# A change to a kernel

A Trainium2 kernel in raw Bass. Each change is traced through the code before it is run; then its result is given, and at the end why.

## The inputs

From the reference program:

~~~python
D_MODEL = 1024
BATCH = 1
SEQ = 512
DEPTH = 2
DEC_BATCH = 1
DEC_SEQ = 32
PAST_LEN = 256
CHUNK = 64
QBLK = 128
RBLK = 16
N_AB = (DEPTH + 1) // 2
N_CD = DEPTH // 2
A_HEADS = 4
A_DK = 128
A_DV = 128
B_HEADS = 4
B_DK = 64
B_DV = 128
B_GATE_RANK = 16
B_GATE_NORM = 16.0
C_HEADS = 8
C_HD = 64
D_HEADS = 8
D_KV_HEADS = 2
D_HD = 64
IDX_HEADS = 4
IDX_DIM = 64
IDX_TOPK_MAX = 256
IDX_SCALE = (IDX_DIM ** -0.5) * (IDX_HEADS ** -0.5)
FFN_HIDDEN = ((8 * D_MODEL // 3 + 255) // 256) * 256
AB_SIZES = (A_HEADS * A_DK, A_HEADS * A_DK, A_HEADS * A_DV, A_HEADS * A_DV,
            B_HEADS * B_DK, B_HEADS * B_DK, B_HEADS * B_DV, B_HEADS * B_DV, B_GATE_RANK)
AB_IN = sum(AB_SIZES)
AB_MIX = A_HEADS * A_DV + B_HEADS * B_DV
CD_SIZES = (C_HEADS * C_HD, C_HEADS * C_HD, C_HEADS * C_HD, C_HEADS,
            D_HEADS * D_HD, D_KV_HEADS * D_HD, D_KV_HEADS * D_HD, IDX_HEADS * IDX_DIM, IDX_DIM, IDX_HEADS)
CD_IN = sum(CD_SIZES)
F32 = jnp.float32
def setup_inputs(seed: int = 0) -> dict:
    key = jax.random.key(seed)
    ks = iter(jax.random.split(key, 32))
    def nrm(shape, scale=1.0, offset=0.0):
        return offset + scale * jax.random.normal(next(ks), shape, dtype=F32)
    return {
        'x_prompt': nrm((BATCH, SEQ, D_MODEL)),
        'x_sample': nrm((DEC_BATCH, DEC_SEQ, D_MODEL)),
        'state_hgrn': nrm((N_AB, DEC_BATCH, A_HEADS, A_DK, A_DV), 0.5),
        'state_gla': nrm((N_AB, DEC_BATCH, B_HEADS, B_DK, B_DV), 1.0),
        'cache_fox_k': nrm((N_CD, DEC_BATCH, PAST_LEN, C_HEADS, C_HD)),
        'cache_fox_v': nrm((N_CD, DEC_BATCH, PAST_LEN, C_HEADS, C_HD)),
        'cache_fox_logf': jax.nn.log_sigmoid(nrm((N_CD, DEC_BATCH, PAST_LEN, C_HEADS), 0.5, 2.0)),
        'cache_dsa_k': nrm((N_CD, DEC_BATCH, PAST_LEN, D_KV_HEADS, D_HD)),
        'cache_dsa_v': nrm((N_CD, DEC_BATCH, PAST_LEN, D_KV_HEADS, D_HD)),
        'cache_dsa_ik': nrm((N_CD, DEC_BATCH, PAST_LEN, IDX_DIM)),
        'norm_mix': nrm((DEPTH, D_MODEL), 0.05, 1.0),
        'norm_ffn': nrm((DEPTH, D_MODEL), 0.05, 1.0),
        'norm_final': nrm((D_MODEL,), 0.05, 1.0),
        'ab_w_in': nrm((N_AB, D_MODEL, AB_IN), D_MODEL ** -0.5),
        'ab_w_out': nrm((N_AB, AB_MIX, D_MODEL), AB_MIX ** -0.5),
        'hgrn_lb_logits': nrm((N_AB + 1, A_HEADS * A_DK), 0.5),
        'hgrn_gnorm': nrm((N_AB, A_DV), 0.05, 1.0),
        'gla_w_gk': nrm((N_AB, B_GATE_RANK, B_HEADS * B_DK), B_GATE_RANK ** -0.5),
        'gla_b_gk': nrm((N_AB, B_HEADS * B_DK), 0.1),
        'gla_gnorm': nrm((N_AB, B_DV), 0.05, 1.0),
        'cd_w_in': nrm((N_CD, D_MODEL, CD_IN), D_MODEL ** -0.5),
        'cd_w_out': nrm((N_CD, CD_MIX, D_MODEL), CD_MIX ** -0.5),
        'fox_f_bias': nrm((N_CD, C_HEADS), 0.1, 2.0),
        'ffn_w_in': nrm((DEPTH, D_MODEL, 2 * FFN_HIDDEN), D_MODEL ** -0.5),
        'ffn_w_out': nrm((DEPTH, FFN_HIDDEN, D_MODEL), FFN_HIDDEN ** -0.5),
    }
def setup_inputs(seed=0):
    import zlib
    import numpy as np
    out = dict(_drawn_inputs(seed))
    spreads = {}
    factors = {}
    for name, (base, spread) in spreads.items():
        noise = np.random.default_rng([zlib.crc32(name.encode()), seed]).standard_normal(out[name].shape)
        drawn = base * np.exp(spread * noise) if base else spread * noise
        out[name] = __import__('jax').numpy.asarray(drawn.astype(out[name].dtype))
    for name, factor in factors.items():
        out[name] = (out[name] * factor).astype(out[name].dtype)
    return out
~~~

## The kernel

This version passes the check below. Parts that the changes do not touch are left out, as marked.

~~~python
from contextlib import ExitStack
import concourse.bass as bass
from concourse import mybir
ALU = mybir.AluOpType
ACT = mybir.ActivationFunctionType
F32 = mybir.dt.float32
F32R = mybir.dt.float32r
BF16 = mybir.dt.bfloat16
U32 = mybir.dt.uint32
AX_X = mybir.AxisListType.X
P = 128
SLOTS = 4
LEAD = 2
# ... lines 14 to 23 left out
def build(nc, I, O):
    D = I["x_prompt"].shape[2]
    TP = I["x_prompt"].shape[1]
    TS = I["x_sample"].shape[1]
    T = TP + TS
    KT = D // P
    NT = TP // P
    HALF = T // 2
# ... lines 32 to 40 left out
    BLK = 32
    MID = BLK // 2 - 1
    NB = TP // BLK
    CHUNK = 64
    KS = PAST + TS
    TOPP = min(256, TP // 4)
    TOPS = min(256, KS // 4)
# ... lines 48 to 80 left out
    NU = len(units)
# ... lines 82 to 110 left out
        for e, c0 in enumerate([AG + i * P] if kind == "a" else [BG + 2 * i * P, BG + (2 * i + 1) * P]):
            unit_chunk(c_gates[u], c0)
            order.append(("turn", u, e))
    C_O0 = len(plan)
# ... lines 115 to 168 left out
    at_f1 = order.index(C_F[1])
    order[at_f1:at_f1] = [("o1", m) for m in range(KT)]
    order.insert(order.index(C_M1), "norm")
    jof = {key: j for j, key in enumerate(order)}
    for c0 in (0, C_BV, C_M1, C_CV):
        for c in range(c0 + 1, c0 + 4):
            jof[c] = jof[c0]
    with ExitStack() as ctx:
# ... lines 177 to 186 left out
        oh, ol = sb("o_hi", [P, KT, T], F32R), sb("o_lo", [P, KT, T], F32R)
        raw = sb("w_raw", [P, SLOTS, EW])
        wh, wl = sb("w_hi", [P, SLOTS, EW], F32R), sb("w_lo", [P, SLOTS, EW], F32R)
        idx2 = nc.alloc_sbuf_tensor_at("idx2", [P, TP], F32, offset=o_at + 4 * 4 * T)
        rest_sb = oh[0:TS, 0, 0:512]
        rows2 = ol[:, KT - 1, 0:KT * 2 * TS].rearrange("p (k t) -> p k t", k=KT)
# ... lines 193 to 199 left out
        arena = sb("arena", [P, AR])
        ps = ctx.enter_context(nc.psum_tensor("ps", [P, 8, 512], F32))
        used = [0]
        def area(n):
            used[0] += n
            assert used[0] <= AR, used[0]
            return arena[:, used[0] - n:used[0]]
        raw_landed = [sem(f"raw_landed{s}") for s in range(SLOTS)]
# ... lines 208 to 220 left out
        o_hi, o_lo = sem("o_hi"), sem("o_lo")
# ... lines 222 to 247 left out
        rcol = small[:, 44:44 + NT + 1]
        x_out = arena[:, 6000:6000 + KT * T].rearrange("p (k t) -> p k t", k=KT)
        y_sb = arena[:, 0:(NT + 1) * D].rearrange("p (i d) -> p i d", i=NT + 1)
# ... lines 251 to 259 stand in the diff
            return pair_free[jof[c] % 2]
        def wait_freed(eng, c, it=0):
            eng.wait_ge(frees(c), jof[c] // 2 + 1 + 2 * it)
        token_tiles = ((P, 0, NT), (TS, NT, NT + 1))
        b_last = 2 * (jof[C_END - 1] % 2)
# ... lines 265 to 277 left out
        rst = area((NB + 1) * ADV).rearrange("p (n v) -> p n v", n=NB + 1)
# ... lines 279 to 287 left out
        tail_, ee = small[:, 33:33 + NB + 1], small[:, 50:50 + NB + 1]
# ... lines 289 to 293 left out
        r_kt, r_ktm, r_att, r_attm, r_w, r_r, r_intra, r_o, r_ors, r_tm, r_ot, m0_out = (sem(n) for n in (
# ... lines 295 to 302 left out
        heads_before, UD, UA = ([sum(n[kind] for kind, _ in units[:u]) for u in range(NU + 1)]
# ... lines 304 to 306 left out
        NW = 5
# ... lines 308 to 359 left out
        s_m1in, s_m1c, c_turned, c_out, m1_out = (sem(n) for n in ("m1_in", "m1_const", "cache_turned", "cache_taken", "m1_out"))
# ... lines 361 to 379 left out
        ring = [2 * (jof[C_CQ[1]] % 2), 2 * (jof[C_CQ[1]] % 2) + 1, 4, 5, 2 * (jof[C_CV] % 2), 2 * (jof[C_CV] % 2) + 1]
        FILL = C_CQ[2:4] + [C_DQ[0], C_DK] + C_DQ[1:4]
        NF = 2 * len(FILL)
        KEYS_AT = [0, 1, 2, 3, 4, 9, 10]
        BEFORE_AT = [14, 15, 16, 17, 18, 19, 20, 21, 22, 23, 24]
        AFTER_AT = [13, 15, 17, 19, 22]
        assert len(BEFORE_AT + AFTER_AT) == 2 * KT and FILL == list(range(FILL[0], C_O1))
# ... lines 387 to 389 left out
        hi_at = {2 * j: FILL[j] + SLOTS for j in range(len(FILL))}
        for j in range(4):
            hi_at[[s for s in range(2 * NS) if 4 * j + 3 in pieces(s, 0) + pieces(s, 1)][0]] = C_O1D + j
        assert len(hi_at) == 11 and [hi_at[s] for s in sorted(hi_at)] == list(range(FILL[0] + SLOTS, C_F[1]))
# ... lines 394 to 398 left out
        def _(sp):
            def load(c, it=0, at=None):
                if c >= SLOTS or not isinstance(it, int):
                    sp.wait_ge(lo_done, c - SLOTS + 1 + 4 * it)
                for parts, shape, sub, src in plan[c]:
                    v = raw[parts, c % SLOTS, 0:shape[0] * shape[1]].rearrange("p (k n) -> p k n", k=shape[0])
                    v = v[:, sub, :] if isinstance(sub, slice) else v[:, sub[0], sub[1]]
                    sp.dma_start(v, src if at is None else at).then_inc(raw_landed[c % SLOTS], 16)
            def ffn_part(l, cb, itp, r0, n):
                with sp.Fori(0, n // 2) as i:
                    for k in range(4):
                        load(cb + k, itp + i, w_f1[l][:, :, bass.ds((i * 2 + k // 2 + r0) * P + (k % 2) * FH, P)])
                with sp.Fori(0, 2) as i:
                    for k in range(4):
                        load(cb + 2 * n + k, itp + i, w_f2[l][:, bass.ds(r0, n), bass.ds((i * 4 + k) * P, P)])
            def ffn(l):
                with sp.Fori(0, 2) as part:
                    ffn_part(l, C_F[l], part * 6, part * PART, PART)
                ffn_part(l, C_F[l] + 48, 0, 2 * PART, FT - 2 * PART)
            for i in range(NT):
                sp.dma_start(x_in[:, i, :], I["x_prompt"][0, i * P:(i + 1) * P, :]).then_inc(x_landed[i], 16)
            sp.dma_start(xs_in, I["x_sample"][0]).then_inc(x_landed[NT], 16)
            for c in range(SLOTS):
                load(c)
            sp.dma_start(s0h, I["state_hgrn"][0, 0].rearrange("h k v -> k h v")).then_inc(s_m0in, 16)
            for e in range(2):
                sp.dma_start(s0g[e * BDK:(e + 1) * BDK], I["state_gla"][0, 0].rearrange("(i e) k v -> e k i v", e=2)[e]).then_inc(s_m0in, 16)
            sp.dma_start(wgk[:, :], I["gla_w_gk"][0]).then_inc(s_m0in, 16)
            for c in range(SLOTS, C_F[0]):
                load(c)
            sp.wait_ge(m0_out, 16 * N_M0_OUT)
            for dst, name in ((ck_raw, "fox_k"), (cvc, "fox_v"), (dk_raw, "dsa_k"), (dvc, "dsa_v")):
                sp.dma_start(dst, I["cache_" + name][0, 0].rearrange("(i p) h n -> p i (h n)", p=P)).then_inc(s_m1in, 16)
            for e in range(2):
                sp.dma_start(ik_raw[:, :, e * IDX:(e + 1) * IDX], I["cache_dsa_ik"][0, 0].rearrange("(i p) n -> p i n", p=P)).then_inc(s_m1in, 16)
            sp.dma_start(lf_raw, I["cache_fox_logf"][0, 0].rearrange("(i p) n -> p i n", p=P)).then_inc(s_m1in, 16)
            sp.dma_start(fb, I["fox_f_bias"][0:1, :].broadcast_to([P, CH])).then_inc(s_m1in, 16)
            ffn(0)
# ... lines 437 to 439 left out
            for i in range(NT + 1):
                if i in (1, 3):
                    sp.wait_ge(y_scaled, i // 2 + 1)
                else:
                    sp.wait_ge(y_ready, i // 2 + 1)
                dst = O["y_prompt"][0, i * P:(i + 1) * P, :] if i < NT else O["y_sample"][0]
                sp.dma_start(dst, y_sb[0:P if i < NT else TS, i, :]).then_inc(s_out, 16)
            sp.wait_ge(s_out, 16 * (NT + 1))
            sp.wait_ge(m0_out, 16 * N_M0_OUT)
            sp.wait_ge(m1_out, 16 * 12)
        @block.gpsimd
        def _(pool):
            ch = Chain(pool, pool_s)
            def attention():
                lo_after = {min(2 * s + 5, 2 * NX - 1): [c] for s, c in hi_at.items()}
                lo_after[3] = [C_DQ[0], C_DK]
                for x in range(2 * NX):
# ... lines 457 to 461 left out
                    for c in lo_after.get(x, []):
# ... lines 463 to 471 left out
            def lo(c, it=0):
                pool.wait_ge(hi_done, c + 1 + 4 * it)
                s = c % SLOTS
# ... lines 475 to 510 left out
            for c in range(C_M1, C_DQ[0]):
                lo(c)
                if c - LEAD in C_CK + C_CQ[0:2]:
                    k = c - LEAD
                    tile = kT[:, C_CK.index(k), :] if k in C_CK else qT[:, C_CQ.index(k), :]
# ... lines 516 to 520 left out
        def _(act):
            ch = Chain(act, act_s)
            def hi(c, it=0):
                if isinstance(it, int) and c >= C_END:
                    return
                s = c % SLOTS
                act.wait_ge(raw_landed[s], landed[c] + 16 * it)
                if c >= SLOTS:
                    wait_done(act, c - SLOTS, it)
                act.activation(wh[:, s, :], raw[:, s, :], ACT.Copy).then_inc(hi_done, 1)
            def first_x():
# ... lines 532 to 539 left out
                for k in range(KT):
# ... lines 541 to 543 left out
                    act.activation(oh[:, k, :], xT[:, k, :], ACT.Copy, scale=pc("mix0", k)).then_inc(raw_hi, 1)
# ... lines 545 to 595 left out
            def ffn_part(l, cb, itp, hx, n, last=False):
                with act.Fori(0, n // 2) as i:
                    it = itp + i
                    for k in range(4):
                        hi(cb + k + LEAD, it)
                        if k % 2 == 0:
                            wait_freed(act, cb + k, it)
                            act.activation(fsig[:, k // 2, :], fg[:, k // 2, :], ACT.Sigmoid).then_inc(f_sig, 1)
                        else:
                            wait_freed(act, cb + k, it)
# ... lines 606 to 621 left out
            hp = [SLOTS + LEAD + 2]
            def ahead(c):
                while hp[0] <= c + LEAD:
                    hi(hp[0])
                    hp[0] += 1
# ... lines 627 to 641 left out
            def decays(u):
# ... lines 643 to 646 left out
                act.activation(tx[:, u % 2, :], tail_[:, NB - 1:NB + 1], ACT.Exp, scale=scale).then_inc(u_act, 1)
# ... lines 648 to 655 left out
            def out_gate(u, e):
                c = c_gates[u][e]
                ahead(c)
                act.activation(small[:, 111:112], eps_c, ACT.Sigmoid)
                act.wait_ge(o_lo, heads_before[u])
                wait_done(act, c)
                act.activation(two(gate[:, e, :]), pair(c), ACT.Sigmoid).then_inc(gate_sig, 1)
            def turned_keys(u):
                act.wait_ge(r_kt, u + 1)
                if u > 0:
                    act.wait_ge(r_w, NW * u)
# ... lines 667 to 670 left out
            def states(u):
                kind, i, hs, s0 = unit(u)
                act.wait_ge(state_final, 2 * (u + 1))
                for ko, kz, vc, hd in hs:
                    for out, n in (("p_", NB - 1), ("s_", NB)):
                        dst = O[out + "hgrn"][0, 0, hd] if kind == "a" else O[out + "gla"][0, 0, hd - AH]
                        act.dma_start(dst, rst[ko:ko + kz, n, :]).then_inc(m0_out, 16)
            def head_out(u, e):
                h = heads_before[u] + e
                act.wait_ge(r_o, h + 1)
                if h > 0:
                    act.wait_ge(r_ors, h)
                ob = obank(e)
                for t in range(NT):
                    ins = act.activation(osq[:, t * P:(t + 1) * P], ps[:, ob, t * P:(t + 1) * P], ACT.Square, accum_out=rss[e][:, t:t + 1])
                ch.link(ins)
                ch.link(act.activation(osq[0:TS, 0:P], ps[0:TS, ob + 1, 0:P], ACT.Square, accum_out=rss[e][0:TS, NT:NT + 1]))
                for m, i0, i1 in token_tiles:
                    r = rss[e][0:m, i0:i1]
                    ins = act.activation(r, r, ACT.Sqrt, bias=eps_c[0:m], scale=1.0 / ADV)
                ins.then_inc(r_ors, 1)
            def head_hi(u, e):
                h = heads_before[u] + e
                wait_freed(act, ("turn", u, e))
                act.activation(oh[:, unit(u)[2][e][3], :], osb, ACT.Copy).then_inc(o_hi, 1)
            def copy_rest(c0, N):
                act.activation(rest_sb[:, 0:N], ps[TS:2 * TS, 2 * (jof[c0] % 2), 0:N], ACT.Copy).then_inc(rest_copied, 1)
            def wait_rest(c0):
                act.wait_ge(rest_added, SECTIONS.index(c0) + 1)
            def wait_tile(c0, i):
                if i == NT - 1:
                    wait_done(act, c0 + 3)
                else:
                    act.wait_ge(tile_done, NT * TM.index(c0) + i + 2)
            def take_rest(c0, N):
                act.wait_ge(tile_done, NT * TM.index(c0) + 1)
                copy_rest(c0, N)
            def take_values(c0, v0, rows=None):
                for c in range(c0, c0 + 4):
                    ahead(c)
                def sample_row():
                    act.activation(val[0:TS, NT, v0:v0 + 512], ps[0:TS, 2 * (jof[c0] % 2), :], ACT.Copy,
# ... lines 713 to 726 left out
            jl = 2 * (jof[C_LR] % 2)
            act.activation(two(lrT), ps[0:RANK, jl:jl + 2, 0:HALF], ACT.Copy).then_inc(frees(C_LR), 1)
# ... lines 729 to 738 left out
            for u in range(NU):
                turned_keys(u)
                if u > 0:
                    head_hi(u - 1, last(u - 1))
                if u + 1 < NU:
# ... lines 744 to 762 stand in the diff
                ahead(c)
                wait_done(act, c)
                act.activation(dst.rearrange("p (h t) -> p h t", h=2), pair(c), ACT.Copy, scale=scale).then_inc(frees(c), 1)
# ... lines 766 to 780 left out
            def attention():
# ... lines 782 to 804 left out
                def outputs(x):
                    dsa, t = OUT[pairs_end.index(x)]
                    act.wait_ge(at_v, x + 1)
                    b = ps[:, 6, :]
                    if t is not None:
                        act.activation(oh[:, 4 * dsa + t, 0:TP], b, ACT.Copy).then_inc(at_h, 1)
                        return
                    for e in range(2):
                        r = slice(e * HD, (e + 1) * HD)
                        bv = b[r, 0:2 * P].rearrange("p (t e n) -> p t e n", t=4, e=2)[:, :, e, :]
                        ins = act.activation(oh[r, 4 * dsa:4 * dsa + 4, TP:T], bv, ACT.Copy)
                    ins.then_inc(at_h, 1)
                def take_key(i):
                    if i == 0:
                        act.wait_ge(m1_out, 16 * 6)
                    elif i == NT + 1:
                        act.wait_ge(m1_out, 16 * 10)
                    act.wait_ge(k_turned, i + 1)
                    if i <= NT:
                        m = P if i < NT else TS
                        ins = act.activation(k_out[0:m, i, :], ps[0:m, 7, :], ACT.Copy)
                    elif i == NT + 1:
                        ins = act.activation(k_out[:, 0:NT, 0:P], ps[:, 7, :].rearrange("p (i n) -> p i n", i=NT), ACT.Copy)
                    else:
                        ins = act.activation(k_out[0:TS, NT, 0:P], ps[0:TS, 7, 0:P], ACT.Copy)
                    ins.then_inc(k_taken, 1)
                exps(0)
                exps(1)
                ahead(C_DQ[0] - LEAD)
                exps(2)
# ... lines 835 to 844 stand in the diff
                        exps(2 * s + 4)
                        exps(2 * s + 5)
                    if s in hi_at:
                        hi(hi_at[s])
# ... lines 849 to 852 left out
                    elif s == KEYS_AT[NT]:
                        act.wait_ge(k_taken, NT + 1)
                        out_tm("fox_k", k_out)
                    elif s == KEYS_AT[NT + 2]:
# ... lines 857 to 859 left out
            hp[0] = C_M1 + LEAD
            for c in range(C_M1, C_M1 + 4):
                ahead(c)
            rms(2, 2 * (jof["norm"] % 2))
            take_rest(C_M1, TBW)
            for i in range(NT + 1):
                m, b = (P, 4 + i) if i < NT else (TS, 2 * (jof[C_M1] % 2))
# ... lines 867 to 872 left out
            ahead(C_CK[0])
# ... lines 874 to 900 left out
            ahead(C_CQ[1])
            relus(3)
            take(C_CQ[1], qT[:, 1], 1.0 / 8.0)
            for c in range(C_CV, C_CV + 4):
                ahead(c)
# ... lines 906 to 908 left out
            for i in range(NT + 1):
                m, b = (P, 4 + i) if i < NT else (TS, 2 * (jof[C_CV] % 2))
# ... lines 911 to 917 left out
            for m in range(KT):
                if m in (3, 5):
                    hi(C_F[1] + (m - 3) // 2)
# ... lines 921 to 931 left out
        def _(pe):
            PASSES = ((wh, 0), (wh, 1), (wl, 0))
            def wait_pair(j, jx=0):
                if j >= 2 or not isinstance(jx, int):
                    pe.wait_ge(pair_free[j % 2], j // 2 + jx)
# ... lines 937 to 944 stand in the diff
                        ready(k)
                    for a, (w, x) in enumerate(PASSES):
                        for h in range(2):
                            mm = pe.matmul(ps[0:M, b + h, 0:HALF], w[:, s, k * M:(k + 1) * M],
                                           xs[x][:, k, h * HALF:(h + 1) * HALF],
                                           start=(begin and k == ks[0] and a == 0), stop=(end and k == ks[-1] and a == 2))
                if end:
                    mm.then_inc(chunk_done, 1)
# ... lines 953 to 974 left out
            def first_section():
                bank_free = [(xc_act, 1), (xc_dve, 1), (xc_act, 2), (xc_dve, 2), (xc_dve, 4)]
                def product(q, kk, a, i):
                    k, (w, x) = 2 * q + kk, PASSES[a]
                    out = ps[:, 4 + i, :] if i < NT else ps[0:TS, 2 * (jof[0] % 2), :]
                    return pe.matmul(out, (oh, ol)[x][:, k, i * P:min(T, (i + 1) * P)], w[:, q, kk * 512:(kk + 1) * 512],
# ... lines 981 to 1007 left out
            def norm(n, b=6):
                pe.wait_ge(s_acc, (KT - 1) * (n + 1))
                if n < 4:
                    for h in range(2):
                        mm = pe.matmul(ps[:, b + h, 0:HALF], ones[:, :], acc[:, h * HALF:(h + 1) * HALF], start=True, stop=True)
                if n in (0, 2, 4):
                    for i in range(NT + 1):
                        m = P if i < NT else TS
                        mm = pe.matmul(ps[0:m, b, HALF + i:HALF + i + 1], acc[:, i * P:i * P + m], ones[:, 0:1],
# ... lines 1017 to 1033 left out
            def ffn_part(l, cb, itp, hx, n, first=False, last=False):
                xr = xready(1 + 2 * l)
                if first:
                    job(cb, (xh, xl), itp, ready=xr)
                    norm(1 + 2 * l)
                    for k in range(1, 4):
                        job(cb + k, (xh, xl), itp, ready=xr)
                with pe.Fori(int(first), n // 2) as i:
                    for k in range(4):
                        job(cb + k, (xh, xl), itp + i, ready=xr)
                if last and l == 0:
                    turn_caches()
                with pe.Fori(0, 2) as i:
                    for k in range(4):
                        job(cb + 2 * n + k, (oh, ol), itp + i, n=n, ready=lambda k: pe.wait_ge(f_lo, FT * l + hx + k + 1))
# ... lines 1049 to 1052 left out
            def half_job(n):
# ... lines 1054 to 1056 left out
                if n:
                    pe.wait_ge(fill_free, n)
                    taken = sum(a < n - 1 for a in KEYS_AT)
# ... lines 1060 to 1063 left out
                for k in range(KT):
                    for a, (w, x) in enumerate(PASSES):
                        mm = pe.matmul(ps[:, 7, 0:HALF], w[:, c % SLOTS, k * P:(k + 1) * P], (xh, xl)[x][:, k, h * HALF:(h + 1) * HALF],
                                       start=(k == 0 and a == 0), stop=(k == KT - 1 and a == 2))
                mm.then_inc(chunk_done if h else fill_done, 1)
            def first_rows(n):
# ... lines 1070 to 1076 left out
                for k in range(4):
                    for a, (w, x) in enumerate(PASSES):
                        mm = pe.matmul(ps[:, 7, 0:HALF], w[:, c % SLOTS, k * 2 * P + e * P:k * 2 * P + (e + 1) * P],
                                       (oh, ol)[x][:, k, h * HALF:(h + 1) * HALF],
                                       start=(k == 0 and a == 0), stop=(k == 3 and a == 2))
                mm.then_inc(chunk_done if n % 4 == 3 else fill_done, 1)
            def last_rows(m, ks, begin=True, end=True):
                c, e, b = C_O1D + m // 2, m % 2, 2 * (jof["o1", m] % 2)
                if begin:
                    pe.wait_ge(lo_done, c + 1)
                    wait_pair(jof["o1", m])
                for k in ks:
                    for a, (w, x) in enumerate(PASSES):
                        for h in range(2):
                            mm = pe.matmul(ps[:, b + h, 0:HALF], w[:, c % SLOTS, k * 2 * P + e * P:k * 2 * P + (e + 1) * P],
                                           (oh, ol)[x][:, 4 + k, h * HALF:(h + 1) * HALF],
                                           start=(begin and k == ks[0] and a == 0), stop=(end and k == ks[-1] and a == 2))
                if end:
                    mm.then_inc(chunk_done if e else o1_done, 1)
            def out_projection(c0, ready, m0=0):
                for m in range(m0, KT):
                    job(c0 + m, (oh, ol), ready=ready)
            def add_rest(c0, N):
                pe.wait_ge(rest_copied, SECTIONS.index(c0) + 2)
# ... lines 1101 to 1107 stand in the diff
                        pe.wait_ge(sc_relu, 12 + i + 1)
                    for a, (w, x) in enumerate(PASSES):
                        mm = pe.matmul(ps[:, 4 + i, 0:N], (xh, xl)[x][:, k, i * P:(i + 1) * P], w[:, s, kk * N:(kk + 1) * N],
                                       start=(k == 0 and a == 0), stop=(k == KT - 1 and a == 2))
                    return mm
# ... lines 1113 to 1118 stand in the diff
                            mm = pe.matmul(ps[0:2 * TS, 2 * (jof[c0] % 2), 0:N], rows2[:, 2 * q + kk, :], w[:, s, kk * N:(kk + 1) * N],
                                           start=(q + kk == 0 and w is wh), stop=(2 * q + kk == KT - 1 and w is wl))
                    return mm
                for q in range(KT // 2 - 1):
# ... lines 1123 to 1144 left out
            def key_jobs(u):
                kind, i, hs, s0 = unit(u)
                if kind == "b":
                    j = jof["gk", u]
                    wait_pair(j)
                    wait_freed(pe, C_LR)
                    for h in range(2):
                        mm = pe.matmul(ps[:, 2 * (j % 2) + h, 0:HALF], wgk[:, i * P:(i + 1) * P],
                                       lrT[:, h * HALF:(h + 1) * HALF], start=True, stop=True)
                    mm.then_inc(gk_done, 1)
                job(c_key[u], (xh, xl))
# ... lines 1156 to 1165 left out
            def turn_and_score(u):
                pe.wait_ge(u_dve, UD[u + 1])
                if u > 0:
                    pe.wait_ge(r_r, (NB + 1) * u)
# ... lines 1170 to 1179 left out
                if last(u):
                    wait_pair(jof["score", u])
                    scores(u, 1, 2 * (jof["score", u] % 2))
            def update(u, n, out):
                for ko, kz, vc, hd in unit(u)[2]:
                    q = n % 4 * BLK
                    mm = pe.matmul(out[ko:ko + kz], ktm[q:q + BLK, n // 4, ko:ko + kz], val[q:q + BLK, n // 4, vc:vc + ADV],
                                   start=True, stop=True)
                return mm
            def updates(u):
# ... lines 1190 to 1199 stand in the diff
                pe.wait_ge(r_r, base + NB - 3)
                update(u, NB, ps[:, 4, 0:P]).then_inc(r_w, 1)
                pe.wait_ge(r_r, base + NB)
                for e, (ko, kz, vc, hd) in enumerate(hs):
                    ob = obank(e)
                    if e:
                        wait_freed(pe, ("score", u))
                        pe.wait_ge(r_r, base + NB + 1)
# ... lines 1208 to 1215 left out
                    for n in range(1, NB + 1):
                        t, o = n // 4, n % 4 * BLK
                        st = rst[ko:ko + kz, n - 1, :] if n < NB else s0[ko:ko + kz, :]
# ... lines 1219 to 1222 left out
            def turn_outputs(u, e):
                j = jof["turn", u, e]
# ... lines 1225 to 1232 left out
            job(C_LR, X0, M=RANK, ready=xready(0))
            pe.wait_ge(s_m0in, 64)
            key_jobs(0)
            job(c_query[0], X0)
            pe.wait_ge(s_val, NT)
            tm_section(C_BV, BH * BDV)
            for u in range(NU):
                more, g = u + 1 < NU, list(c_gates[u])
                turn_and_score(u)
                if more:
                    key_jobs(u + 1)
                else:
                    job(g.pop(0), X0)
                updates(u)
                if more:
                    job(c_query[u + 1], X0)
                else:
                    heads = [k for k in range(KT) if k != unit(u)[2][0][3]]
                    job(C_O0, (oh, ol), ready=lambda k: pe.wait_ge(o_lo, KT - 1), ks=heads, end=False)
                outputs(u)
# ... lines 1253 to 1264 stand in the diff
                    for i in range(NT + 1):
                        b, o = 4 + 2 * n + i // 2 if i < NT else 5 + 2 * n, (i % 2) * P if i < NT else 2 * P
                        w_ = P if i < NT else TS
                        mm = pe.transpose(ps[0:m, b, o:o + w_], stage[0:w_, i, c0:c0 + m], ident[0:w_, 0:w_])
                mm.then_inc(i_turned, 1)
            def scores(n):
# ... lines 1271 to 1273 left out
                q0, m = ((n + 1) * P, P) if n < 3 else (TP, TS)
                for h in range(4):
# ... lines 1276 to 1278 left out
                    q = iqT[r0:r0 + IDX, a, q0:q0 + m]
# ... lines 1280 to 1285 left out
            def attention():
                def heads_of(x):
# ... lines 1288 to 1290 left out
                    for k in ([h] if tiles is not None else range(4 * h, 4 * h + 4)):
# ... lines 1292 to 1294 left out
                        qs, ks = (dq_s[r, t, :], dk_s[r, :]) if dsa else (qT[r, t, TP:T], kT[r, t, TP:T])
                        out.append((k, t, e, kT[r, 0 if dsa else t, :], dkc[r, :] if dsa else ckc[r, t, :], slice(c0, c0 + HD), 32 * (k % 4),
                                    qs, ks))
                    return out
                def masks(x):
# ... lines 1300 to 1303 left out
                    elif x in (2, 3):
                        pe.wait_ge(cv_out, x - 1)
                    elif x == 4:
# ... lines 1307 to 1324 left out
                def logits(s):
                    pair_x = (2 * s, 2 * s + 1)
                    dsa, t = OUT[[n for n, x in enumerate(pairs_end) if 2 * s <= x][0]]
                    if dsa or t not in (0, 1):
                        pe.wait_ge(fill_free, {(0, 2): 2, (0, 3): 4, (0, None): 4, (1, 0): 8, (1, 1): 10, (1, 2): 12}.get((dsa, t), NF))
                    pe.wait_ge(at_m, 2 * s + 2)
                    tiles = groups[2 * s][1]
                    if tiles is None:
                        for x in pair_x:
                            L = lbank(x)
                            for k, t, e, _, kc_, _, o, qs, ks in heads_of(x):
                                pe.matmul(L[o:o + 32, 0:PAST], qs, kc_, start=False, stop=True, skip_group_check=True,
                                          tile_position=(e * HD, o))
                                mm = pe.matmul(L[o:o + 32, PAST:KS], qs, ks, start=False, stop=True,
# ... lines 1339 to 1395 left out
                for s in range(2 * NS + 1):
# ... lines 1397 to 1400 left out
                    if s == 2 * NS - 1:
                        pe.wait_ge(at_o, 9)
                        for e in range(2):
                            pe.wait_ge(at_c[e], 2 * NS - 2)
                        last_rows(1, range(3), end=False)
# ... lines 1406 to 1416 stand in the diff
                        values(s - 1)
                    if s + 2 < 2 * NS:
                        logits(s + 2)
            def turn_key(i):
                pe.wait_ge(fill_free, KEYS_AT[i] + 2)
                if i < NT:
                    for t in range(4):
                        mm = pe.transpose(ps[:, 7, t * P:(t + 1) * P], kT[:, t, i * P:(i + 1) * P], ident[:, :])
                elif i == NT:
                    for t in range(4):
                        mm = pe.transpose(ps[0:TS, 7, t * P:(t + 1) * P], kT[:, t, TP:T], ident[:, :])
                elif i == NT + 1:
                    for j in range(NT):
                        mm = pe.transpose(ps[:, 7, j * P:(j + 1) * P], kT[:, 0, j * P:(j + 1) * P], ident[:, :])
                else:
                    mm = pe.transpose(ps[0:TS, 7, 0:P], dk_s, ident[:, :])
                mm.then_inc(k_turned, 1)
            X1 = (xh, xl)
            pe.wait_ge(c_out, 5)
            def mixer_norm():
                wait_pair(jof["norm"])
                norm(2, 2 * (jof["norm"] % 2))
            tm_section(C_M1, TBW, ready=xready(2), between=mixer_norm)
            job(C_CK[0], X1)
# ... lines 1441 to 1443 left out
            job(C_CK[1], X1)
# ... lines 1445 to 1452 left out
            job(C_CK[2], X1)
            scores(0)
            job(C_CK[3], X1)
            scores(1)
            job(C_CQ[0], X1)
            scores(2)
            job(C_CQ[1], X1, ks=list(range(0, KT // 2)), end=False)
            scores(3)
            job(C_CQ[1], X1, ks=list(range(KT // 2, KT)), begin=False)
# ... lines 1462 to 1469 left out
            last_rows(0, range(3), end=False)
# ... lines 1471 to 1476 left out
            def turn_x(i, ks):
                n, b = P if i < NT else TS, Y_BANK[i]
                for k in ks:
                    mm = pe.transpose(ps[0:n, b + k // 4, (k % 4) * P:(k % 4 + 1) * P], x_out[:, k, i * P:i * P + n], ident[:, :])
                if KT - 1 in ks:
# ... lines 1482 to 1495 left out
        def _(dve):
# ... lines 1497 to 1573 left out
            def ffn_part(l, cb, itp, hx, n, last=False):
                with dve.Fori(0, n // 2) as i:
                    it = itp + i
                    for k in range(2):
# ... lines 1578 to 1581 left out
                        wait_done(dve, g, it)
# ... lines 1583 to 1587 left out
                        wait_done(dve, u, it)
# ... lines 1589 to 1626 left out
            def decays(u):
# ... lines 1628 to 1636 left out
                mid, end = b[:, :, MID:MID + 1], b[:, :, BLK - 1:BLK]
                dve.tensor_tensor(blocks(t2), b, mid.broadcast_to([P, NB + 1, BLK]), ALU.subtract).then_inc(u_dve, 1)
                dve.tensor_tensor(c3(tail_), end, mid, ALU.subtract).then_inc(u_dve, 1)
                dve.tensor_copy(c3(ee), mid).then_inc(u_dve, 1)
                dve.wait_ge(u_dve, d0 + p + 4)
                dve.tensor_tensor(ee[:, 1:NB], ee[:, 1:NB], tail_[:, 0:NB - 1], ALU.add).then_inc(u_dve, 1)
# ... lines 1643 to 1651 left out
            def queries(u):
# ... lines 1653 to 1664 left out
                dve.tensor_tensor(blocks(q2[:, r, :]), blocks(qp[:, r, :]), c3(ex[r]).broadcast_to([P, NB + 1, BLK]), ALU.mult)\
                   .then_inc(u_dve, 1)
            def out_gate(u, e):
                c = c_gates[u][e]
                dve.wait_ge(gate_sig, heads_before[u] + e + 1)
                dve.tensor_tensor(two(gate[:, e, :]), two(gate[:, e, :]), pair(c), ALU.mult).then_inc(frees(c), 1)
            def mask_scores(u, e):
# ... lines 1672 to 1674 left out
                b0 = 2 * (jof["score", u] % 2) if e else 6
                for b in range(2):
                    dve.copy_predicated(tiles(att[:, e, 2 * b * P:2 * (b + 1) * P]),
                                        pm.rearrange("p (o l) -> p o l", o=1).broadcast_to([P, 2, P]),
                                        tiles(ps[:, b0 + b, 0:2 * P])).then_inc(att_parts if e else r_attm, 1)
                dve.copy_predicated(att[0:TS, e, TP:T], pm[0:TS, 0:TS], ps[0:TS, b0 + 1, 2 * P:2 * P + TS])\
# ... lines 1681 to 1687 stand in the diff
                    else:
                        dve.wait_ge(r_r, (NB + 1) * u + n)
                        dve.scalar_tensor_tensor(out=rst[:, n, :], in0=rst[:, n - 1, :], scalar=ex[u % 2][:, n:n + 1], in1=w,
                                                 op0=ALU.mult, op1=ALU.add).then_inc(r_r, 1)
            def final_states(u):
                dve.wait_ge(r_w, NW * u + 5)
                dve.scalar_tensor_tensor(out=rst[:, NB, :], in0=unit(u)[3], scalar=ex[u % 2][:, NB:NB + 1], in1=ps[:, 4, 0:P],
                                         op0=ALU.mult, op1=ALU.add).then_inc(r_r, 1)
                dve.wait_ge(r_r, (NB + 1) * (u + 1))
                for n in (NB - 1, NB):
                    dve.tensor_scalar(rst[:, n, :], rst[:, n, :], tx[:, u % 2, n - NB + 1:n - NB + 2], None, ALU.mult).then_inc(state_final, 1)
            def head_norm(u, e):
                h, ob = heads_before[u] + e, obank(e)
                dve.wait_ge(r_ors, h + 1)
                dve.wait_ge(r_w, NW * (u + 1))
# ... lines 1703 to 1712 left out
            def head_gate(u, e):
                h, key = heads_before[u] + e, ("turn", u, e)
                dve.wait_ge(r_ot, h + 1)
                dve.wait_ge(o_lo, h)
                wait_freed(dve, c_gates[u][e])
                gn, b0 = pc("ga" if units[u][0] == "a" else "gb"), 2 * (jof[key] % 2)
# ... lines 1719 to 1724 left out
            def head_lo(u, e):
# ... lines 1726 to 1729 left out
                dve.tensor_tensor(ol[:, hd, :], osb, oh[:, hd, :].bitcast(F32), ALU.subtract).then_inc(o_lo, 1)
# ... lines 1731 to 1746 left out
            for u in range(NU):
# ... lines 1748 to 1755 left out
                if u + 1 < NU:
                    key_gates(u + 1)
                else:
                    out_gate(u, 0)
                states(u)
                if u + 1 < NU:
                    decays(u + 1)
                    keys(u + 1)
                if u + 1 < NU:
# ... lines 1765 to 1768 left out
                if u + 1 < NU:
# ... lines 1770 to 1851 left out
            def take_first_rows(n):
# ... lines 1853 to 1857 left out
                xv = xT[:, m, h * HALF:(h + 1) * HALF]
                dve.tensor_tensor(xv, ps[:, 7, 0:HALF], xv, ALU.add).then_inc(fill_free, 1)
            def attention():
# ... lines 1861 to 1884 left out
                def outputs(x):
                    pi = pairs_end.index(x)
# ... lines 1887 to 1889 left out
                    if t is not None:
                        dve.tensor_tensor(ol[:, 4 * dsa + t, 0:TP], b, oh[:, 4 * dsa + t, 0:TP].bitcast(F32), ALU.subtract).then_inc(at_o, 1)
                        return
                    for e in range(2):
                        r = slice(e * HD, (e + 1) * HD)
                        bv = b[r, 0:2 * P].rearrange("p (t e n) -> p t e n", t=4, e=2)[:, :, e, :]
                        ins = dve.tensor_tensor(ol[r, 4 * dsa:4 * dsa + 4, TP:T], bv, oh[r, 4 * dsa:4 * dsa + 4, TP:T].bitcast(F32), ALU.subtract)
# ... lines 1897 to 1909 left out
                for s in range(2 * NS + 1):
                    late = 2 if s < LATE[0] else 3 if s < LATE[1] else None
# ... lines 1912 to 1928 left out
                        sums(2 * s + 5)
                    if late is not None:
                        replace(late)
                        if s in TWICE:
# ... lines 1933 to 1939 stand in the diff
                    for step in (largest, replace):
                        for tile in tiles:
                            step(tile)
            logf_and_cum()
            QUARTER = TOPP // 32
            for n in range(4):
# ... lines 1946 to 1950 left out
                    rounds([0], QUARTER)
                elif n == 2:
                    rounds([0, 1], QUARTER // 2)
# ... lines 1954 to 1960 stand in the diff
            ffn(1)
            dve.wait_ge(s_rt, 3)
            for m, i0, i1 in token_tiles:
                dve.reciprocal(rcol[0:m, i0:i1], rcol[0:m, i0:i1]).then_inc(s_rt, 1)
# ... lines 1965 to 1982 left out
    arrays, I, O = {}, {}, {}
# ... lines 1984 to 1986 left out
        I[name] = nc.dram_tensor(f"in_{name}", a.shape, mybir.dt.from_np(a.dtype), kind="ExternalInput").ap()
# ... lines 1988 to 1999 left out
~~~

## The check

Each version is built for the chip and then run in the instruction-level simulator with its race detector on. The run must end, and the outputs must be finite and agree with the reference within bounds. A version can fail by a data race, a semaphore race, a deadlock, NaN or inf, wrong values, a read of memory that it has not written, or a refusal by the build. The simulator fills memory that was never written with NaN and refuses most reads of bytes that still belong to an earlier tile. The race detector takes semaphore waits and drains, with what follows from them, as order. Queue order serves between TensorE's matmuls and transposes, except in the row-tile case below; on another engine it does not order a compute instruction's write after an earlier compute instruction's read, whatever the distance. It also counts as data races, when nothing orders them, two engines on one PSUM bank and 32-partition quadrant, reads included; two matmuls from different row tiles of one tiling mode into one bank and quadrant; and two Pool instructions in which different Q7 cores both read or both write the same 16 partitions, the cores being counted from each operand's start partition. A wait on an engine's compute instruction covers its earlier compute instructions. Most reads of SBUF or PSUM bytes last written under another tensor's name are refused, padding included.

## Change 1, to the kernel above

~~~diff
--- before.py
+++ after.py
@@ -251,9 +251,11 @@
         fsig = arena[:, 0:2 * T].rearrange("p (r t) -> p r t", r=2)
         fh = arena[:, 2 * T:4 * T].rearrange("p (r t) -> p r t", r=2)
         fg = arena[:, 4 * T:6 * T].rearrange("p (r t) -> p r t", r=2)
+        OWN = {C_O0 + 1: 4, C_O0 + 2: 6}
+        def bank(c):
+            return OWN.get(c, 2 * (jof[c] % 2))
         def pair(c):
-            b = 2 * (jof[c] % 2)
-            return ps[:, b:b + 2, 0:HALF]
+            return ps[:, bank(c):bank(c) + 2, 0:HALF]
         def wait_done(eng, c, it=0):
             eng.wait_ge(chunk_done, c + 1 + 4 * it)
         def frees(c):
@@ -744,19 +746,24 @@
                     key_gates(u + 1)
                     query_gate(u + 1)
                     decays(u + 1)
-                for step in (head_out, out_gate) if u + 1 < NU else (out_gate, head_out):
-                    step(u, 0)
+                if u + 1 < NU:
+                    head_out(u, 0)
+                    out_gate(u, 0)
+                else:
+                    out_gate(u, 0)
+                    ahead(C_O0 + SLOTS - 1 - LEAD)
+                    head_out(u, 0)
                 states(u)
                 if last(u):
                     head_out(u, 1)
                     head_hi(u, 0)
                     out_gate(u, 1)
             head_hi(NU - 1, last(NU - 1))
-            ahead(C_O0 - 1)
-            assert hp[0] == C_O0 + LEAD
             for m in range(KT):
-                hi(C_O0 + m + LEAD)
+                if m + SLOTS < KT + LEAD:
+                    ahead(C_O0 + SLOTS + m - LEAD)
                 next_x(1, C_O0, m)
+            assert hp[0] == C_O0 + KT + LEAD
             rms(1)
             ffn(0)
             def take(c, dst, scale=1.0):
@@ -835,10 +842,10 @@
                 exps(3)
                 ahead(C_DK - LEAD)
                 for s in range(2 * NS + 1):
+                    if s in KEYS_AT:
+                        take_key(KEYS_AT.index(s))
                     if s < 2 * NS:
                         copy_turned(s)
-                    if s in KEYS_AT:
-                        take_key(KEYS_AT.index(s))
                     if 2 * s - 1 in pairs_end:
                         outputs(2 * s - 1)
                     if s + 2 < 2 * NS:
@@ -937,8 +944,9 @@
             def job(c, xs, it=0, n=KT, M=P, ready=None, ks=None, begin=True, end=True):
                 if begin:
                     pe.wait_ge(lo_done, c + 1 + 4 * it)
-                    wait_pair(jof[c], 2 * it)
-                s, b = c % SLOTS, 2 * (jof[c] % 2)
+                    if c not in OWN:
+                        wait_pair(jof[c], 2 * it)
+                s, b = c % SLOTS, bank(c)
                 ks = ks or list(range(n))
                 for k in ks:
                     if ready is not None:
@@ -1101,7 +1109,6 @@
                 pe.matmul(ps[0:TS, 2 * (jof[c0] % 2), 0:N], ident_r[:, :], rest_sb[:, 0:N], start=False, stop=True,
                           skip_group_check=True).then_inc(rest_added, 1)
             def tm_section(c0, N, ready=None, between=None):
-                wait_pair(jof[c0])
                 def tile(q, kk, i):
                     k, s = 2 * q + kk, (c0 + q) % SLOTS
                     if c0 == C_CV and k == 0:
@@ -1113,6 +1120,7 @@
                 def sample_rows(q):
                     s = (c0 + q) % SLOTS
                     if q == 0:
+                        wait_pair(jof[c0])
                         pe.wait_ge(rows_paired, 4 if c0 >= C_M1 else 2)
                     for kk in range(2):
                         for w in (wh, wl):
@@ -1190,10 +1198,11 @@
                 wait_freed(pe, C_BV)
                 pe.wait_ge(r_ktm, 3 * (u + 1))
                 pe.wait_ge(r_attm, 3 * (u + 1))
-                for q in range(4):
+                for q0 in (0, 2):
                     for t in range(NT):
-                        mm = update(u, 4 * t + q, ps[:, 4 + q, t * P:(t + 1) * P])
-                    mm.then_inc(r_w, 1)
+                        for q in (q0, q0 + 1):
+                            mm = update(u, 4 * t + q, ps[:, 4 + q, t * P:(t + 1) * P])
+                    mm.then_inc(r_w, 2)
             def outputs(u):
                 kind, i, hs, s0 = unit(u)
                 base = (NB + 1) * u
@@ -1253,12 +1262,15 @@
                 for e in range(last(u) + 1):
                     if g:
                         job(g.pop(0), X0)
+                    elif not more:
+                        pe.wait_ge(r_r, (NB + 1) * NU)
+                        job(C_O0 + 1, (oh, ol), ks=heads, end=False)
                     turn_outputs(u, e)
-            job(C_O0 + 1, (oh, ol), ks=heads, end=False)
+            job(C_O0 + 2, (oh, ol), ks=heads, end=False)
             pe.wait_ge(o_lo, KT)
-            for c in (C_O0, C_O0 + 1):
+            for c in (C_O0, C_O0 + 1, C_O0 + 2):
                 job(c, (oh, ol), ks=[unit(NU - 1)[2][0][3]], begin=False)
-            out_projection(C_O0, lambda k: None, 2)
+            out_projection(C_O0, lambda k: None, 3)
             ffn(0)
             def turn_idx(cols4):
                 for n, (c0, m) in enumerate(cols4):
@@ -1406,11 +1418,11 @@
                     if s < 2 * NS:
                         turn(2 * s)
                         turn(2 * s + 1)
+                    if s in KEYS_AT:
+                        turn_key(KEYS_AT.index(s))
                     if s + 2 < 2 * NS:
                         masks(2 * s + 4)
                         masks(2 * s + 5)
-                    if s in KEYS_AT:
-                        turn_key(KEYS_AT.index(s))
                     for n in pieces(s, True):
                         first_rows(n)
                     if s >= 1:
@@ -1681,7 +1693,7 @@
                    .then_inc(frees(("score", u)) if e else r_attm, 1)
             def states(u):
                 for n in range(NB):
-                    dve.wait_ge(r_w, NW * u + min(n + 1, 4))
+                    dve.wait_ge(r_w, NW * u + (2 if n < 2 else 4))
                     w = ps[:, 4 + n % 4, n // 4 * P:(n // 4 + 1) * P]
                     if n == 0:
                         dve.tensor_copy(rst[:, 0, :], w).then_inc(r_r, 1)
@@ -1933,7 +1945,7 @@
                             rounds([late], 1)
                         if s + 1 in LATE:
                             chosen(late)
-            LATE, TWICE = (12, 20), (1, 4, 7, 10, 12)
+            LATE, TWICE = (12, 19), (1, 4, 7, 10, 12, 14)
             pending = {}
             def rounds(tiles, n):
                 for r in range(n):
@@ -1954,7 +1966,7 @@
             rounds([0, 1], 2 * QUARTER + QUARTER // 2)
             chosen(0)
             rounds([1], QUARTER // 2)
-            assert LATE[0] + 4 == TOPP // 8 and LATE[1] - LATE[0] + 1 == TOPS // 8
+            assert LATE[0] + 4 == TOPP // 8 and LATE[1] - LATE[0] + 2 == TOPS // 8
             attention()
             dve.wait_ge(fill_free, NF + 2 * KT)
             add_back(3, C_O1)
~~~

### Trace

**Step 1. Inventory.**
- Hunk 1: `OWN` and `bank(c)`. C_O0+1 goes to PSUM banks 4,5 and C_O0+2 to 6,7; `pair` follows.
- Hunk 2 (ACT): the last unit gets `ahead(C_O0 + SLOTS - 1 - LEAD)` before `head_out`, and the out-projection loop a new `hi` schedule.
- Hunk 3 (ACT): `take_key` before `copy_turned`.
- Hunk 4 (PE): `job` skips `wait_pair` for OWN chunks.
- Hunks 5, 6: `tm_section`'s `wait_pair` moves into `sample_rows(0)`.
- Hunk 7: `updates` writes two banks alternately and increments `r_w` by 2.
- Hunk 8: C_O0+1 starts before the last turn, C_O0+2 after it; the projection resumes at 3.
- Hunk 9 (PE): `turn_key` before `masks`.
- Hunk 10 (DVE): `states` waits for 2 or 4.
- Hunks 11, 12: LATE (12,19), TWICE gains 14, assert changed.

**Step 2. How many heads has the last unit?** `heads` drops one head, `unit(u)[2][0][3]`, and job C_O0 waits `o_lo, KT - 1` before `outputs(u)`. Seven heads are therefore complete before the last unit's outputs, so that unit has one head. Its `g` is emptied by `job(g.pop(0), X0)`. At e=0 the `elif not more` branch runs once, and `heads` is already bound.

**Step 3. Are banks 4,5 free for C_O0+1?** Their last users before it are the state updates and the final update, `ps[:, 4, 0:P]`. The new wait is `r_r >= (NB+1)*NU`, with NB=16, so 17 per unit; the 17th increment is the DVE read of bank 4 in `final_states`. Could `obank(0)` contain 4 or 5? Its definition is left out. `outputs` lets e=0 start at `base + NB`, before bank 4 is read, while e=1 waits for `base + NB + 1`. Head 1 must then own bank 4 and, with `ob + 1`, bank 5; head 0 has 6,7. The printed waits fit only this disjoint layout, so C_O0+1 does not touch head 0's output.

**Step 4. Are banks 6,7 free for C_O0+2?** It is issued after `turn_outputs(NU-1, 0)`, which transposes what `head_norm` made from `obank(0)`; `head_norm` itself waited on `r_ors`, after ACT's reads. The wait lines of `turn_outputs` are left out, but its operand depends on those DVE reads. The next user of 6,7 is `norm(1)`, behind `s_acc >= 14`, which needs every x tile including the one from C_O0+2.

**Step 5. Pair counts without `wait_pair`.** `frees(c)` still goes by `jof[c] % 2`. Can C_O0+1's free come before the turn's and satisfy a wait wrongly? C_O0+1 ends only after `pe.wait_ge(o_lo, KT)`, and `head_lo` follows `head_gate`, the reader of the turn's banks. C_O0's free precedes C_O0+2's, since chunk_done rises in the order C_O0, +1, +2 and the add-back goes by m. C_O0+3 waits for j//2, which counts C_O0+1's free. The counts remain ordered.

**Step 6. Accumulation across the split.** Each bank gets `start` at its first k, and the later piece has `begin=False`. C_O0, C_O0+1 and C_O0+2 sit in different banks and the turn in the opposite pair, so no start clears another open group's bits.

**Step 7. Weight slots on ACT.** After `out_gate`, `ahead(C_O0+1)` runs `hi` through C_O0+3. That last one needs chunk_done >= C_O0, chunk C_O0-1 being the last gate, already issued by PE before `updates` and waited for in `out_gate`. The load needs lo_done >= C_O0, already reached for that gate job. In the loop, m=0 gives `hi(C_O0+4)`, waiting for chunk C_O0; m=5 gives `hi(C_O0+9)`, waiting for C_O0+5; m=6 fails 10 < 10. `hp` ends at C_O0+10 = C_O0+KT+LEAD, so the assert holds. Each `hi` waits for chunk m, which `next_x(m)` needs anyway; no cycle. Pool's `lo` order is left out.

**Step 8. `updates` and row tiles.** The contraction is 32 rows at partition `n % 4 * 32`, a different row tile per q. Alternating q=0 and q=1 could run two row tiles together; they write banks 4 and 5, later 6 and 7. Row tile q always goes to bank 4+q, so no two row tiles meet in a bank. DVE's read of bank 4 after the first increment stands beside PE writes to 6,7 only.

**Step 9. `r_w` values.** Per unit: 2, 4, then 5 from the final update, matching NW=5. n=0 and 1 wait for 2, and n=2..15 for 4. n=4, bank 4 at t=1, is already covered. A wait on the last matmul of each `q0` group covers earlier PE instructions. Is an increment of 2 legal? The Trainium skill's overview gives compute semaphores an increment of 1 against DMA's 16; its printed form is a general count, and no tool message refuses 2. This remains a residual build risk.

**Step 10. `tm_section`.** Tiles write banks 4+i; only the sample rows write the pair. Did the removed wait also guard 4 to 7? For C_BV, `pe.wait_ge(s_val, NT)` stands in front. For C_M1, `c_out, 5` covers the turned caches, and norm(1)'s results are consumed by `rms(1)`, which ACT issues before its `ffn(0)`. For C_CV, `sc_relu, 12 + i + 1` guards each tile at k==0. `wait_pair` still precedes the first pair write, and `add_rest` comes later.

**Step 11. Attention order.** `turn_key(i)` at s waits `fill_free >= s+2`. Could it overwrite an untaken key in bank 7? At s=1, half job 2 has waited for one taken key; at s=10, half job 11 waits for sum(a<10)=6. Both lie before it. `masks` writes logits banks, and `first_rows`, the later bank-7 user, still follows. On ACT, `take_key` waits `k_turned`; PE reaches it after `turn(2s)` and `turn(2s+1)`, the first of which is the one that ACT's `copy_turned(s)` consumes. A cycle would need the second turn to wait for the first's copy of that s. Separate `at_c[e]` counters suggest two buffers; the turn lines are left out. Fill consumption is not shown on ACT, and `fill_free` appears on DVE.

**Step 12. Rounds.** TOPP=128 gives 16 rounds: s=0..11 is 12, plus 1,4,7,10 is 16. TOPS=288//4=72 gives 9: s=12..18 is 7, plus 12 and 14 is 9. The assert is 19-12+2=9. `chosen(3)` comes at s=18, after the ninth round and earlier for its consumers.

**Step 13. Weighing.** No fault follows from the printed lines. The riskiest new access is C_O0+1 into banks 4,5 ahead of the last head's turn, closed by `pe.wait_ge(r_r, (NB + 1) * NU)` and the bank split read from `outputs`. Left over are the increment of 2 and the unseen turn waits, both small. The forecast is a pass.

Verdict before the run: it passes the check (chance of passing: 79 in 100).

### Result

The version failed with a data race.

~~~text
RaceCondition: Single-core race (core 0)
WRITE(arena) without proper synchronization with prior op READ(arena) which is PE instruction #1799, but this WRITE is only synchronized with PE instructions through #1756. The current op is SDMA packets on HWDGE queue of SP (qSPDynamicHW) engines 0,1,2,3,4,5,6,7,8,9,10,11,12,13,14,15 (#49 on engine 0).
Prior Instruction I-4509 :  PE Matmult wait:S[pair_free1]>=17 out=[dt.float32@ps_set+1024:[[4096, 128], [1, 128]]] in=[dt.float32@ident_set:[[128, 128], [1, 128]], dt.float32@arena_set+11328:[[17408, 128], [1, 128]]] start_tensor_calc=True stop_tensor_calc=True is_transpose=True tile_size=(128, 128) tile_position=(0, 0) 
Current Instruction I-136 :  SP DMACopy out=[dt.float32@arena_set+11296:[[17408, 128], [128, 2], [1, 128]]] in=[dt.float32@in_cache_dsa_v_set:[[128, 128], [16384, 2], [1, 128]]] queue=qSPDynamicHW mode=Copy oob_is_err=True cce_op=AluOpType.bypass single_packet=False ant_dge_precooked=True  update:S[m1_in]+=16
~~~

## Trying a fix

The writer is SP's load of `cache_dsa_v` at arena columns 11296 to 11551; the reader, I-4509 (PE #1799), transposes columns from 11328 into bank 2, waiting `pair_free1` 17. It is likely the last head's turn. SP waits only for `m0_out` and, in `load(C_O0 + 7)`, for `lo_done` C_O0+4. The latter needs `hi(C_O0 + 3)`. Before the change that `hi` stood behind `head_hi`, whose `wait_freed` covers the turn. The new `ahead(C_O0 + SLOTS - 1 - LEAD)` issues it before `head_out(u, 0)`, so PE order reaches only #1756. SP needs its own order after the last head. `o_lo` at KT follows `head_gate`, which waits `r_ot`. Placed ahead of the `dst, name` loop it guards every cache load and keeps the early weights.

~~~diff
--- before.py
+++ after.py
@@ -430,4 +430,5 @@
                 load(c)
             sp.wait_ge(m0_out, 16 * N_M0_OUT)
+            sp.wait_ge(o_lo, KT)
             for dst, name in ((ck_raw, "fox_k"), (cvc, "fox_v"), (dk_raw, "dsa_k"), (dvc, "dsa_v")):
                 sp.dma_start(dst, I["cache_" + name][0, 0].rearrange("(i p) h n -> p i (h n)", p=P)).then_inc(s_m1in, 16)
~~~

PE already waits for `o_lo` at KT, so the count is reached, and all weight loads before `ffn(0)` stand ahead of the new wait, so no cycle arises. The wait covers the last turn through `head_gate` and likely ACT's `head_hi` through `head_lo`. Risks are another order that the early `hi` removed, such as `next_x(1, C_O0, 0)` or Pool's left-out lines, and a second fault in the attention reordering or the `r_w` increments of 2. Chance of passing: 77 in 100.

The patched version passed the check.

The run confirms that `sp.wait_ge(o_lo, KT)` closes the race; the patched version was not run on a chip. It cures the fault: no cache load can now start before the last head's `head_lo` is done. That I-4509 belongs to the last turn, and that `head_lo` covers `head_hi`, rested on left-out lines. Calling `ahead(C_O0 + SLOTS - 2 - LEAD)` instead would put `hi(C_O0 + 3)` behind `head_hi` again; that was not run.

## Why change 1 failed

A DMA that reuses scratch memory needs an order after that memory's last reader. Here it was never written at the cache loads: it came through the weight pipeline, by `head_hi` and also by `next_x(1, C_O0, 0)`, which takes a product that PE finishes after `pe.wait_ge(o_lo, KT)`. `m0_out` covers the stores in `states`, not the turn after them. A chip would be exposed too: the Trainium skill's overview of the architecture calls unsynchronised access to the same memory a real hazard. Whether data would in fact be corrupted there was not tried.

The trace in hindsight. Step 7 missed the fault. It saw that `ahead(C_O0+1)` runs `hi` through C_O0+3 and computed what that `hi` waits for, but asked only about weight slots and deadlock, not what had depended on its later place. It followed a load needing `lo_done` >= C_O0, while the last one of `for c in range(SLOTS, C_F[0])` needs C_O0+4.

The next printed lines, `sp.wait_ge(m0_out, 16 * N_M0_OUT)` and the DMAs into `ck_raw`, `cvc`, `dk_raw` and `dvc`, had no wait on `o_lo` or on PE. No step visited them, and Step 13 named the PSUM access of C_O0+1 as the riskiest instead and wrongly left over only the increment of 2 and the unseen turn waits. The arena is reused between phases, so the question was who still reads it after `m0_out`.

Step 9's doubt over an increment of 2 was no build refusal: both versions keep `mm.then_inc(r_w, 2)`, the failing one reached the race detector, and the patched version passed. The bank reasoning in Steps 3 and 4 describes code that the patched version keeps.

To carry over. When a step that raises a semaphore is issued earlier, follow that semaphore through every wait that it releases, to the work queued behind them. Check that anything there that reuses memory is still ordered after that memory's last reader.
